# A change to a kernel

A Trainium2 kernel in raw Bass. Each change is traced through the code before it is run; then its result is given, and at the end why.

## The inputs

From the reference program:

~~~python
D_MODEL = 1024
BATCH = 1
SEQ = 128
DEPTH = 1
DEC_BATCH = 1
DEC_SEQ = 512
PAST_LEN = 128
GRID_W = 64
D_SSM = D_MODEL // 2
SSM_CH = 16
N_SSM_GROUPS = D_SSM // SSM_CH
SSM_STATE = 64
D_CONV = D_MODEL // 2
CONV_HEADS = 8
CONV_WIDTH = 3
D_MIX = D_SSM + D_CONV
D_IN = D_SSM + 3 * D_CONV
N_MOD = 6
PEER_HEADS = 8
PEER_NKEYS = 128
PEER_TOPK = 16
PEER_DQ = D_MODEL // 4
N_EXPERTS = PEER_NKEYS ** 2
TOKEN_BLOCK = 128
EPS = 1e-6
kernel_name = "hybrid_s5_shortconv_peer_diffusion_step"
~~~

The reference program's inputs, by name, type and shape:

~~~text
x_prompt: float32 [1, 128, 1024]
x_sample: float32 [1, 512, 1024]
state_ssm_re: float32 [1, 1, 2, 32, 64]
state_ssm_im: float32 [1, 1, 2, 32, 64]
c: float32 [1, 1024]
c_ctx: float32 [1024]
w_mod: float32 [1, 1024, 6144]
b_mod: float32 [1, 6144]
norm1_g: float32 [1, 1024]
norm2_g: float32 [1, 1024]
w_in: float32 [1, 1024, 2048]
lam_re: float32 [1, 2, 32, 64]
lam_im: float32 [1, 2, 32, 64]
log_dt: float32 [1, 2, 32]
b_re: float32 [1, 2, 32, 64, 16]
b_im: float32 [1, 2, 32, 64, 16]
c_re: float32 [1, 2, 32, 16, 64]
c_im: float32 [1, 2, 32, 16, 64]
d_skip: float32 [1, 512]
w_glu: float32 [1, 512, 512]
b_glu: float32 [1, 512]
conv_w: float32 [1, 3, 512]
conv_b: float32 [1, 512]
out_norm_g: float32 [1, 1024]
w_out: float32 [1, 1024, 1024]
w_query: float32 [1, 1024, 2048]
sub_keys: float32 [1, 2, 128, 128]
expert_u: float32 [1, 16384, 1024]
expert_v: float32 [1, 16384, 1024]
final_norm_g: float32 [1024]
~~~

## The kernel

This version passes the check below. Parts that the changes do not touch are left out, as marked.

~~~python
from contextlib import ExitStack
import concourse.bass as bass
from concourse import mybir
F32 = mybir.dt.float32
U32 = mybir.dt.uint32
I32 = mybir.dt.int32
ALU = mybir.AluOpType
ACT = mybir.ActivationFunctionType
AX = mybir.AxisListType
P = 128
D = 1024
KD = D // P
CTX = 128
# ... lines 14 to 18 left out
DC = D // 2
KS = DS // P
GC = 16
# ... lines 22 to 24 left out
Q = 8
NCC = CTX // Q
NCL = LAT // Q
NCH = NCC + NCL
NQ = 2 * NPAIR
NLAG = 2 * Q - 1
SEG = 16
NMOD = 6
NMT = NMOD * KD
MCH = 2
# ... lines 35 to 37 left out
DQ = 256
# ... lines 39 to 48 left out
COL_BMOD = 0
# ... lines 50 to 56 left out
NCOL = COL_OG + KD
# ... lines 58 to 67 left out
def build(nc, xT, condT, cols, w_mod, w_u, w_tiles, w_o, ssm, bc, dskip, skT, w_query, table, y_out, st_out, kfull):
    ctx = ExitStack()
    with ctx:
# ... lines 71 to 74 left out
        bank = [ctx.enter_context(nc.psum_tensor(f"bank{i}", [P, 512], F32)) for i in range(8)]
# ... lines 76 to 79 left out
        r2 = sb("r2", [P, 17408])
        def part(r, a, n):
            return r[:, a:a + n]
        hT = hT_r[:, :].rearrange("p (k t) -> p k t", k=KD)
        wms = [part(r2, 0, 2048), part(r2, 2048, 2048)] + [part(r1, 2048 * i, 2048) for i in range(4)] + [part(r1, 10496, 2048), part(r2, 13056, 2048)]
        wu = part(r2, 4096, 4096).rearrange("p (k m) -> p k m", k=KD)
        BP = [part(r, 0, 4096).rearrange("p (w q s c) -> p w q s c", w=4, q=8, s=Q) for r in (x_r, mix_r)]
        Bb = part(mix_r, 4096, 1024).rearrange("p (r q c) -> p r q c", r=2, q=NQ)
        dsk = part(x_r, 4096, 512)
        BPT = part(r1, 0, 8192).rearrange("p (q r n) -> p q r n", q=NQ, r=2)
        CP = part(r1, 8192, 9216).rearrange("p (r q j c) -> p r q j c", r=2, q=NQ, j=Q + 1)
# ... lines 91 to 97 stand in the diff
        sq = [part(r2, 16000, T), part(r2, 16640, T)]
        uT = part(r2, 12544, 2560).rearrange("p (s m c) -> p s m c", s=Q, m=KS)
        U = part(r2, 4096, NG * NCH).rearrange("p (g c) -> p g c", g=NG)
        Bd = part(r2, 15360, 2048).rearrange("p (r q c) -> p r q c", r=2, q=NQ)
        HH = part(r2, 8192, NCH * 64).rearrange("p (c r d q) -> p c r d q", c=NCH, r=2, d=2)
# ... lines 103 to 109 left out
        Hb = part(r1, 4096, 2048).rearrange("p (c r q) -> p c r q", c=NCL, r=2)
        Hbc = part(r1, 6144, 1024).rearrange("p (c r q) -> p c r q", c=TG, r=2)
        Yc = part(r1, 7168, 1024).rearrange("p (t x) -> p t x", t=Q)
        mixc = part(mix_r, 0, 1024).rearrange("p (k t) -> p k t", k=KD)
# ... lines 114 to 117 left out
        ccx = part(mix_r, 3584, 512).rearrange("p (k t) -> p k t", k=KS)
        cvx = part(mix_r, 4096, 512).rearrange("p (k t) -> p k t", k=KS)
        sqx = [part(mix_r, 4608, 512), part(mix_r, 3584, 512)]
        rcx = part(r2, 7680, 512)
# ... lines 122 to 124 left out
        wt = part(r2, 13312, 2048).rearrange("p (a k m) -> p a k m", a=2, k=KD)
        wtc = [part(x_r, 1024 * (i + 1), 1024).rearrange("p (k m) -> p k m", k=KD) for i in range(4)] + [wt[:, i, :, :] for i in range(2)]
# ... lines 127 to 129 left out
        woB = part(x_r, 1024, 4096).rearrange("p (m k c) -> p m k c", m=4, k=KD)
# ... lines 131 to 135 left out
        wqa = part(mix_r, 1024, 2048).rearrange("p (k m) -> p k m", k=KD)
# ... lines 137 to 153 left out
        ident = sb("ident", [P, P])
        ones = sb("ones", [P, P])
        headones = sb("headones", [P, P])
# ... lines 157 to 162 left out
        colv = sb("colv", [P, NCOL])
        condr = sb("condr", [P, KD, 2])
        cond = sb("cond", [P, KD, TG])
        modT = sb("modT", [P, NMT, 2])
        modrow = sb("modrow", [P, 2, MCH * P])
# ... lines 168 to 172 left out
        AR = sb("AR", [P, 2, NQ])
        AI = sb("AI", [P, 2, NQ])
        fin = sb("fin", [P, 2, NQ])
        sk = sb("sk", [P, 2, NKEY])
        eps_c = sb("eps_c", [P, 1])
        frs = sb("frs", [P, P])
        rsx = rnx = frs[:, :]
        small = sb("small", [P, 4])
# ... lines 181 to 195 left out
        ld_wob = sem("ld_wob")
        ld_xc = sem("ld_xc")
        ld_xl = sem("ld_xl")
        ld_wq0 = sem("ld_wq0")
        ld_wq = sem("ld_wq")
        wtg_in = sem("wtg_in")
# ... lines 202 to 205 left out
        mod_tr = sem("mod_tr")
        mod_free = sem("mod_free")
        mod_ready = sem("mod_ready")
        bp_ready = sem("bp_ready")
        bpt_mm = sem("bpt_mm")
        bpt_ev = sem("bpt_ev")
        cp_ready = sem("cp_ready")
        p9_ready = sem("p9_ready")
        bb_ready = sem("bb_ready")
        bd_ready = sem("bd_ready")
# ... lines 216 to 222 left out
        xs_ready = sem("xs_ready")
        h_ready = sem("h_ready")
        u_mm = sem("u_mm")
# ... lines 226 to 229 left out
        m_mm = sem("m_mm")
# ... lines 231 to 236 left out
        scan_lat = sem("scan_lat")
        hbc_ready = sem("hbc_ready")
        hb_ready = sem("hb_ready")
        zc_mm = sem("zc_mm")
        ccx_ev = sem("ccx_ev")
        chx_ev = sem("chx_ev")
        cvx_ev = sem("cvx_ev")
# ... lines 244 to 250 left out
        sqc_ready = sem("sqc_ready")
        sqc_used = sem("sqc_used")
        rms_c = sem("rms_c")
# ... lines 254 to 274 left out
        dve_seq = sem("dve_seq")
# ... lines 276 to 310 left out
        wtc_in = [sem(f"wtc_in{i}") for i in range(6)]
# ... lines 312 to 314 left out
        NALL = NBLK * HEADS
        NQC = 2 * HEADS
# ... lines 317 to 326 stand in the diff
        @block.sync
        def _(sp):
            w_mod_v = w_mod.rearrange("(k p) m -> p k m", p=P)
            def load_mod(n):
                if n >= 8:
                    sp.wait_ge(mod_mm, n - 7 if n < 10 else n - 1)
                slot = n if n < 8 else n % 2
# ... lines 334 to 341 stand in the diff
            for j in range(4):
                sp.dma_start(hT[:, 2 * j:2 * j + 2, :], xT[:, 2 * j:2 * j + 2, :]).then_inc(ld_x[j], 16)
# ... lines 344 to 347 left out
            sp.dma_start(dsk[0:NCH, :], dskip).then_inc(ld_dsk, 16)
# ... lines 349 to 351 left out
            sp.wait_ge(bpt_mm, 13)
            sp.dma_start(xtc, xT[:, :, 0:CTX]).then_inc(ld_xc, 16)
            sp.wait_ge(d_mm, 1)
            for q in range(4):
                load_conv_ctx(q)
# ... lines 357 to 381 stand in the diff
                if u == 1:
                    sp.wait_ge(yl_mm, 4)
# ... lines 384 to 388 left out
                sp.dma_start(wqb, w_query[:, :, h * DQ:(h + 1) * DQ]).then_inc(ld_wq, 16)
            def load_conv_lat(n):
                sp.wait_ge(zl_mm, 2 * n + 2 if n < 2 else n + 3)
                sp.dma_start(wt[:, n % 2, :, :], w_tiles[n]).then_inc(wtl_in[n % 2], 16)
            def load_out_lat(m):
                sp.wait_ge(zol_mm, m - 3)
                sp.dma_start(woA[:, m - 4, :, :], w_o[:, m, :, :]).then_inc(wol_in[m - 4], 16)
# ... lines 396 to 417 left out
        def _(pe):
            mm = nc.tensor.matmul
            turn = nc.tensor.transpose
            def mod_slab(n):
                stage, k = n // KD, n % KD
                slot = n if n < 8 else n % 2
                pe.wait_ge(wm_in[slot], 16 if n < 8 else ((n - 8) // 2 + 2) * 16)
                if k == 0 and stage:
                    pe.wait_ge(mod_free, 2 * stage)
                for h in range(2):
                    for a in range(4):
                        last = mm(bank[6 + h][TG * a:TG * a + TG, 0:CW], cond[:, k, :], wms[slot][:, (4 * h + a) * CW:(4 * h + a + 1) * CW],
                                  start=(k == 0), stop=(k == KD - 1))
                last.then_inc(mod_mm, 1)
            def mod_turn(stage):
# ... lines 433 to 441 stand in the diff
                mm(bank[4][:, :], ones[:, :], sq[k % 2][:, CTX:T], start=(k == 0), stop=(k == KD - 1))
                mm(bank[5][:, 0:CTX], ones[:, :], sq[k % 2][:, 0:CTX], start=(k == 0), stop=(k == KD - 1)).then_inc(sq_used, 1)
            pe.wait_ge(silu_done, 1)
            for n in range(KD):
# ... lines 446 to 452 stand in the diff
                    pe.wait_ge(bpt_ev, x - 1)
                else:
# ... lines 455 to 463 stand in the diff
                for m in range(KS):
                    last = mm(bank[m][:, :], wu[:, k, m * P:(m + 1) * P], hT[:, k, CTX:T], start=(k == 0), stop=(k == KD - 1))
                    if k == KD - 1:
                        last.then_inc(u_mm, 1)
            def u_select(a):
                for s in range(Q):
                    for j in range(4):
                        if a and s == 0:
                            pe.wait_ge(us_ev, j + 1)
                        row = slice(TG * j, TG * j + TG)
                        col32 = slice(s // 2 * TG, s // 2 * TG + TG)
# ... lines 475 to 505 stand in the diff
            turn_input(13)
# ... lines 507 to 517 stand in the diff
                    pe.wait_ge(s_ev, g - 1)
                for j in range(2):
                    q = 2 * g + j
                    for r in range(2):
                        for a in range(2):
# ... lines 523 to 530 stand in the diff
            for d in range(2):
# ... lines 532 to 542 left out
            for a in range(2):
# ... lines 544 to 552 left out
                last.then_inc(m_mm, 1)
            mod_slab(20)
            mod_slab(21)
            def conv_ctx(r):
# ... lines 557 to 571 stand in the diff
                for term in range(5):
                    r = (term - 1) // 2
                    for a in range(2):
                        for j in range(4):
                            g = 8 * j + 2 * i + a
                            pr = g // 2
# ... lines 578 to 584 left out
                            else:
                                last = mm(out[0:NCC], Hbc[half, 0:NCC, r, pr], CP[half, r, NPAIR + pr, 0:Q, :].rearrange("p j c -> p (j c)"),
# ... lines 587 to 601 stand in the diff
                for k in range(KS):
                    last = mm(bank[5][:, m * P:(m + 1) * P], wt[:, m // 2, (m % 2) * KS + k, :], gTc[:, k, :], start=(k == 0), stop=(k == KS - 1))
            last.then_inc(zgc_mm, 1)
            def y_lat(n, i):
                for term in range(5):
                    r = (term - 1) // 2
                    for a in range(2):
                        for h in range(2):
                            g = 8 * (2 * n + h) + 2 * i + a
                            pr = g // 2
                            half = slice(64 * a, 64 * a + 64)
                            out = bank[YBANK[n][a]][64 * h:64 * h + 64, i * P:(i + 1) * P]
                            if term == 0:
                                last = mm(out, U[:, g, NCC:NCH], M[:, g, :], start=True, stop=False)
                            elif term % 2:
                                last = mm(out, HH[half, NCC:NCH, r, 0, pr], CP[half, r, pr, 1:Q + 1, :].rearrange("p j c -> p (j c)"),
                                          start=False, stop=False)
                            else:
                                last = mm(out, Hb[half, :, r, pr], CP[half, r, NPAIR + pr, 0:Q, :].rearrange("p j c -> p (j c)"),
                                          start=False, stop=(term == 4))
                        if i == 3 and term == 4:
                            last.then_inc(yl_mm, 1)
            def out_ctx(first, ks, ready):
                pe.wait_ge(mixc_ready, ready)
                for m in range(KD):
                    w = (woA if m < 4 else woB)[:, m % 4, :, :]
                    for k in ks:
                        last = mm(bank[3 + m // 4][:, (m % 4) * P:(m % 4 + 1) * P], w[:, k, :], mixc[:, k, :],
# ... lines 630 to 642 stand in the diff
                pe.wait_ge(sqc_ready, 3 + h)
# ... lines 644 to 649 stand in the diff
                    pe.wait_ge(sc_ev, u)
                else:
                    pe.wait_ge(ld_wq0, 16)
# ... lines 653 to 703 left out
            def turn_hidden(b, tg):
                at = HID[b % 2][tg % 2]
# ... lines 706 to 736 left out
            def latent_front(n):
# ... lines 738 to 794 left out
                for m in {37: (0, 1), 38: (2, 3), 40: (4,), 42: (5,), 44: (6,), 46: (7,)}.get(n, ()):
# ... lines 796 to 798 left out
                    mm(bank[6][:, :], ones[:, :], sql[m % 2], start=(m == 0), stop=(m == KD - 1)).then_inc(sql_used, 1)
# ... lines 800 to 810 stand in the diff
            turn_y(0)
# ... lines 812 to 845 left out
        def _(act):
# ... lines 847 to 857 left out
            for k in range(KD):
# ... lines 859 to 861 left out
                A(sq[k % 2], hT[:, k, :], ACT.Square).then_inc(sq_ready, 1)
            act.wait_ge(sq_used, KD)
            A(rs[:, 0:CTX], bank[5][:, 0:CTX], ACT.Sqrt, scale=1.0 / D, bias=eps_c[:, 0:1])
            A(rs[:, CTX:T], bank[4][:, :], ACT.Sqrt, scale=1.0 / D, bias=eps_c[:, 0:1]).then_inc(rms_act, 2)
            def mod_rows(stage):
                for h in range(2):
                    act.wait_ge(mod_mm, KD * (stage + 1))
                    if stage:
                        act.wait_ge(mod_tr, 2 * stage - 1 + h)
                    A(modrow[:, h, :], bank[6 + h][:, 0:CW], ACT.Copy).then_inc(mod_row, 1)
            def modulate(shift, k, c, lo, hi):
# ... lines 873 to 910 stand in the diff
            A(dcol[:, :], bank[3][:, 0:4], ACT.Copy).then_inc(act_seq, 1)
# ... lines 912 to 917 left out
            act.wait_ge(bp_ready, 2)
            for g in range(16):
                d, pr = g // 8, (g % 8) * 2
                act.wait_ge(s_mm, g + 1)
                for r in range(2):
                    src = bank[4 + g % 2][:, 0:4 * NCH].rearrange("p (q r c) -> p c r q", q=2, r=2)[:, :, r, :]
                    if d == 0:
                        last = A(HH[:, 1:NCH, r, 0, pr:pr + 2], src[:, 0:NCH - 1, :], ACT.Copy)
                    else:
                        A(HH[:, NCC:0:-1, r, 1, pr:pr + 2], src[:, 0:NCC, :], ACT.Copy)
                        last = A(HH[:, NCH - 1:NCC:-1, r, 1, pr:pr + 2], src[:, NCC + 1:NCH, :], ACT.Copy)
                last.then_inc(s_ev, 1)
            for n in range(8):
# ... lines 931 to 960 stand in the diff
                  bank[YBANK[n][a]][:, :].rearrange("p (i t c) -> p t i c", i=4, t=Q), ACT.Gelu_apprx_tanh).then_inc(yl_gelu, 1)
            for h in range(2):
                act.wait_ge(x1c_ready, h + 1)
                act.wait_ge(sqc_used, 2 - h)
                A(sqx[h], xtc[:, 4 * h:4 * h + 4, :].rearrange("p k t -> p (k t)"), ACT.Square).then_inc(sqc_ready, 1)
            act.wait_ge(sqc_used, 3)
            A(rnx, bank[1][:, 0:P], ACT.Sqrt, scale=1.0 / D, bias=eps_c[:, 0:1]).then_inc(rms_c, 1)
            act.wait_ge(mod_ready, 2)
            act.wait_ge(xsc_ready, 1)
            for k in range(KD):
                modulate(3, k, 0, 0, CTX).then_inc(h_ready, 1)
            def take_q(u):
                act.wait_ge(q_mm, u + 1)
                A(qT.rearrange("p h t -> p (h t)"), bank[2][:, 0:DQ], ACT.Copy).then_inc(q_ev, 1)
            def take_scores(u):
# ... lines 976 to 978 left out
                A(sc.rearrange("p h t -> p (h t)"), bank[2][:, DQ:2 * DQ], ACT.Copy).then_inc(sc_ev, 1)
            def take_q_lat(u, h):
                act.wait_ge(lq_mm, 2 * (u - HEADS) + h + 1)
                A(qTl[:, h, :], bank[2 + h][:, :], ACT.Copy).then_inc(lq_ev, 1)
            def take_scores_lat(u):
# ... lines 984 to 987 left out
                A(sc.rearrange("p h t -> p (h t)"), bank[2][:, 0:DQ], ACT.Copy).then_inc(sc_ev, 1)
            def exps(t):
                act.wait_ge(cand_ready, t + 1)
                A(e16, top, ACT.Exp, bias=small[:, 0:1], accum_out=small[:, 1:2]).then_inc(exp_done, 1)
# ... lines 992 to 994 left out
            def take_hidden(b, tg):
# ... lines 996 to 998 left out
                at = HID[b % 2][tg % 2]
# ... lines 1000 to 1022 left out
            def latent_front(n):
                if 1 <= n < 5:
                    m = n - 1
                    act.wait_ge(zl_mm, m + 1)
                    A(mixl[:, m, :], bank[4 + m % 2][:, :], ACT.Sigmoid, bias=col(COL_BGLU + m)).then_inc(sgl_ev, 1)
# ... lines 1028 to 1030 left out
                if n == 8:
                    act.wait_ge(sql_used, 4)
                    A(rsl, bank[6][:, :], ACT.Sqrt, scale=1.0 / DS, bias=eps_c[:, 0:1]).then_inc(rms_l, 1)
                for i in range(KS):
                    c = 4 + 6 * i
                    if n == c + 2:
                        act.wait_ge(zl_mm, KS + 3 * i + 1)
                        act.wait_ge(cbl_ev if i else glul_ev, i if i else KS)
                        A(ccl, bank[4][:, :], ACT.Copy).then_inc(ccl_ev, 1)
# ... lines 1040 to 1042 left out
                    if n == c + 9:
                        act.wait_ge(sql_used, KS + 1 + i)
                        act.wait_ge(mixl_ready, 1 + i)
                        A(rsl, bank[6][:, :], ACT.Sqrt, scale=1.0 / (DC // 8), bias=eps_c[:, 0:1]).then_inc(rms_l, 1)
# ... lines 1047 to 1049 left out
                if n == 47:
                    act.wait_ge(sql_used, 2 * KD)
                    A(rsl, bank[6][:, :], ACT.Sqrt, scale=1.0 / D, bias=eps_c[:, 0:1]).then_inc(rms_l, 1)
                if 50 <= n < 53:
                    act.wait_ge(xsl_ready, n - 49)
                    for k in range(3 * (n - 50), min(3 * (n - 50) + 3, KD)):
# ... lines 1056 to 1063 stand in the diff
                    gelu_lat(n, a)
            take_hidden(0, 0)
# ... lines 1066 to 1107 left out
        def _(dve):
            V = nc.vector
            link = Chain(dve, dve_seq)
            tt, ts, stt = V.tensor_tensor, V.tensor_scalar, V.scalar_tensor_tensor
# ... lines 1112 to 1126 left out
            ts(sv[:, 4, :], sv[:, 4, :], PI_IN, -PI_IN, ALU.min, ALU.max).then_inc(ssm_dve, 1)
# ... lines 1128 to 1142 left out
                n *= 2
            link(*[V.tensor_copy(P9r[:, j, :, :], P9[:, Q - j, :, :]) for j in range(Q + 1)])
# ... lines 1145 to 1151 stand in the diff
            link(V.reciprocal(sv[:, 2, :], sv[:, 1, :]))
            im = P9[:, 1, 1, :]
# ... lines 1154 to 1162 left out
            V.tensor_copy(sv[:, 9, :], sv[:, 4, :]).then_inc(bb_ready, 1)
            dve.wait_ge(rms_act, 2)
            link(V.reciprocal(rs, rs))
            for k in range(KD):
                tt(hT[:, k, :], hT[:, k, :], rs, ALU.mult).then_inc(xs_ready, 1)
            def chunk_inputs(n):
                d, h = n // 2, n % 2
                if n >= 2:
# ... lines 1171 to 1199 stand in the diff
            ct = tv.rearrange("p (q j c) -> p q j c", q=4, j=Q + 1)
            for q4 in range(CP_POOL, NQ, 4):
                q = slice(q4, q4 + 4)
                J = Q + 1
                w = P9 if q4 < NPAIR else P9r
                pw = [w[:, :, r, q].rearrange("p s (q a) -> p q s a", a=1).broadcast_to([P, 4, J, GC]) for r in range(2)]
                cv = [bcs[:, 2 + r, q, :].rearrange("p q (a c) -> p q a c", a=1).broadcast_to([P, 4, J, GC]) for r in range(2)]
                o = [CP[:, r, q, :, :] for r in range(2)]
                link(tt(o[0], pw[0], cv[0], ALU.mult), tt(ct, pw[1], cv[1], ALU.mult))
# ... lines 1209 to 1216 stand in the diff
            n = 1
            while n < SEG:
                x, o = slice(n - 1, n), slice(n, 2 * n)
                xr, xi = (v[:, x, :].broadcast_to([P, n, NQ]) for v in (PR, PI))
# ... lines 1221 to 1225 left out
            def lag_blocks():
                zero = (Q - 1) * GC
                dst = Ksb[:, :, zero:zero + GC]
# ... lines 1229 to 1233 left out
                tt(dst, dst, dm[:, :, :], ALU.add).then_inc(k_ev, 1)
            NJ = NCH // SEG
            step_a = part(mix_r, 0, 64).rearrange("p (j r x) -> p j r x", j=1, r=2)
            step_b = part(mix_r, 64, 64).rearrange("p (j r x) -> p j r x", j=1, r=2)
            many_a = part(r2, 15360, 256).rearrange("p (j r x) -> p j r x", j=NJ - 1, r=2)
            many_b = part(r2, 15616, 256).rearrange("p (j r x) -> p j r x", j=NJ - 1, r=2)
            seg = HHs.rearrange("p (j i) r x -> p j i r x", i=SEG)
            def advance(prev, cur, ta, tb, re, im):
                link(tt(ta, prev, re, ALU.mult),
                     tt(tb[:, :, 0, :], prev[:, :, 1, :], im[:, :, 0, :], ALU.mult),
                     tt(tb[:, :, 1, :], prev[:, :, 0, :], im[:, :, 1, :], ALU.mult))
                link(tt(ta, ta, cur, ALU.add))
                return tt(cur, ta, tb, ALU.add)
            def spread(v, n):
                return v[:, :, :].rearrange("p (a r) x -> p a r x", a=1).broadcast_to([P, n, 2, NQ])
# ... lines 1249 to 1266 stand in the diff
            ccx1 = ccx.rearrange("p k t -> p (k t)")
            tt(ccx1, ccx1, bank[1][:, :], ALU.mult).then_inc(chx_ev, 1)
# ... lines 1269 to 1272 left out
            dve.wait_ge(zc_mm, 12)
            tt(mixc[:, KS:KD, :].rearrange("p k t -> p (k t)"), cvx.rearrange("p k t -> p (k t)"), bank[2][:, :], ALU.mult).then_inc(cvx_ev, 1)
            def enter_segment(j):
                s0 = j * SEG
                cur = HHs[:, s0:s0 + SEG, :, :]
                last = HHs[:, s0 - 1:s0, :, :].broadcast_to([P, SEG, 2, NQ])
                link(tt(seg_a, last, PR.rearrange("p i (a x) -> p i a x", a=1).broadcast_to([P, SEG, 2, NQ]), ALU.mult),
                     tt(seg_b[:, :, 0, :], last[:, :, 1, :], PI, ALU.mult), tt(seg_b[:, :, 1, :], last[:, :, 0, :], PI, ALU.mult))
# ... lines 1281 to 1288 stand in the diff
            dve.wait_ge(cvx_ev, 1)
            for m in range(KS):
                last = stt(mixc[:, KS + m, :], mixc[:, KS + m, :], col(COL_OG + KS + m), rcx[:, m * P:(m + 1) * P], ALU.mult, ALU.mult)
# ... lines 1292 to 1305 stand in the diff
                for j in range(4):
# ... lines 1307 to 1320 stand in the diff
                    dve.wait_ge(sc_ev, t + 1)
                    dve.nop(nofuse=True)
                b, h8 = t // HEADS, t % HEADS
                src = sc if t < NQC else scst[:, h8, b - 2, :].rearrange("p (h n) -> p h n", h=2)
# ... lines 1325 to 1476 left out
        def _(pool):
            G_ = nc.gpsimd
# ... lines 1479 to 1487 left out
            G_.iota(iota[:, :], [[1, TOPK]], base=0, channel_multiplier=0, allow_small_or_imprecise_dtypes=True).then_inc(consts, 1)
            link(G_.memset(esel, 0.0), G_.tensor_tensor(diag16[:, :], fold[:, 0:GC], fold[:, GC:TG], ALU.add))
            for a in range(2):
# ... lines 1491 to 1496 stand in the diff
                q = slice(q4, q4 + 4)
                w = P9 if q4 < NPAIR else P9r
                J = Q + 1
                pw = [w[:, :, r, q].rearrange("p s (q a) -> p q s a", a=1).broadcast_to([P, 4, J, GC]) for r in range(2)]
# ... lines 1501 to 1504 left out
                link(T_(o[0], o[0], tp, ALU.subtract))
                link(T_(o[1], pw[0], cv[1], ALU.mult), T_(tp, pw[1], cv[0], ALU.mult))
# ... lines 1507 to 1518 stand in the diff
                pool.wait_ge(topk_done, G + 1)
# ... lines 1520 to 1544 left out
    out["w_tiles"] = np.concatenate([conv, glu.reshape(KS // 2, P, KD, P)], axis=0)
    out["w_o"] = tiles(a["w_out"][0]).transpose(1, 0, 2, 3)
# ... lines 1547 to 1575 left out
~~~

## The check

Each version is built for the chip and then run in the instruction-level simulator with its race detector on. The run must end, and the outputs must be finite and agree with the reference within bounds. A version can fail by a data race, a semaphore race, a deadlock, NaN or inf, wrong values, a read of memory that it has not written, or a refusal by the build. The simulator fills memory that was never written with NaN and refuses most reads of bytes that still belong to an earlier tile.

## Change 1, to the kernel above

~~~diff
--- before.py
+++ after.py
@@ -91,7 +91,6 @@
         bcs = part(r2, 8192, 2048).rearrange("p (v q c) -> p v q c", v=4, q=NQ)
         P9 = part(r2, 10240, 576).rearrange("p (j r q) -> p j r q", j=Q + 1, r=2)
         P9r = part(r2, 10816, 576).rearrange("p (j r q) -> p j r q", j=Q + 1, r=2)
-        P9n = part(r2, 15104, 256).rearrange("p (j q) -> p j q", j=Q)
         tp = part(r2, 11392, 576).rearrange("p (q j c) -> p q j c", q=4, j=Q + 1)
         tv = part(r2, 11968, 576)
         rs = part(r2, 15360, T)
@@ -317,10 +316,11 @@
         NCONV = 3 * KS
         ACC = [(0, 1), (6, 7)]
         HID = [((4, 5), (0, 1)), ((4, 5), (6, 7))]
+        WTC = [0, 1, 2, 3, 4, 5, 0, 1, 2, 3, 0, 1]
         YBANK = [(6, 7), (0, 5)]
         MBANK = [(0, 1, 4, 5), (2, 3, 4, 5)]
         HID_AT = {3: (0,), 4: (1,), 5: (2,), 6: (3,), 7: ()}
-        CP_POOL = 8
+        CP_POOL = 4
         CW = MCH * P
         OUT_BANK = [4, 5, 7]
         block = ctx.enter_context(nc.Block())
@@ -334,8 +334,8 @@
                 sp.dma_start(wms[slot], w_mod_v[:, n % KD, n // KD * 2048:(n // KD + 1) * 2048]).then_inc(wm_in[slot], 16)
             def load_conv_ctx(q):
                 if q >= 6:
-                    sp.wait_ge(zc_mm, q - 5)
-                sp.dma_start(wtc[q % 6], w_tiles[3 * (q % 4) + q // 4]).then_inc(wtc_in[q % 6], 16)
+                    sp.wait_ge(zc_mm, (1, 2, 3, 4, 7, 8)[q - 6])
+                sp.dma_start(wtc[WTC[q]], w_tiles[3 * (q % 4) + q // 4]).then_inc(wtc_in[WTC[q]], 16)
             sp.dma_start(condr[:, :, :], condT).then_inc(ld_cond, 16)
             sp.dma_start(colv[:, :], cols).then_inc(ld_cond, 16)
             sp.dma_start(ssmv[:, :, :], ssm).then_inc(ld_ssm, 16)
@@ -357,25 +357,25 @@
             sp.wait_ge(us_mm, 2)
             for q in range(4, 6):
                 load_conv_ctx(q)
-            for n in range(18, 22):
+            for n in range(18, 24):
                 load_mod(n)
             for q in range(6, 10):
                 load_conv_ctx(q)
-            for n in range(22, 24):
-                load_mod(n)
+            sp.wait_ge(m_mm, 2)
+            sp.dma_start(wqa, w_query[:, :, 0:DQ]).then_inc(ld_wq0, 16)
+            sp.wait_ge(zc_mm, 6)
+            for j in range(2):
+                sp.dma_start(wt[:, j, :, :], w_tiles[NCONV + j]).then_inc(wtg_in, 16)
             for q in range(10, 12):
                 load_conv_ctx(q)
             sp.wait_ge(zc_mm, 10)
-            sp.dma_start(woB, w_o[:, 4:8, :, :]).then_inc(ld_wob, 16)
+            sp.dma_start(woB[:, 2:4, :, :], w_o[:, 6:8, :, :]).then_inc(ld_wob, 16)
             sp.wait_ge(zc_mm, 12)
-            for j in range(2):
-                sp.dma_start(wt[:, j, :, :], w_tiles[NCONV + j]).then_inc(wtg_in, 16)
+            sp.dma_start(woB[:, 0:2, :, :], w_o[:, 4:6, :, :]).then_inc(ld_wob, 16)
             sp.wait_ge(mod_mm, 24)
             sp.dma_start(woA, w_o[:, 0:4, :, :]).then_inc(ld_woa, 16)
             sp.wait_ge(scan_ctx, 1)
             sp.dma_start(st_out, fin[:, :, :]).then_inc(st_dma, 16)
-            sp.wait_ge(m_mm, 2)
-            sp.dma_start(wqa, w_query[:, :, 0:DQ]).then_inc(ld_wq0, 16)
             sp.wait_ge(zoc_mm, 2)
             sp.dma_start(xtl, xT[:, :, CTX:T]).then_inc(ld_xl, 16)
             def load_query(u):
@@ -433,9 +433,12 @@
                 for h in range(2):
                     pe.wait_ge(mod_row, 2 * stage + h + 1)
                     sel = ident[:, :].rearrange("p (a c) -> p a c", c=TG)[:, :, 0:2]
+                    at = COL_BMOD + 16 * stage + 8 * h
+                    out = bank[6 + h][:, CW:CW + 16]
                     for m in range(MCH):
-                        last = mm(bank[6 + h][:, CW + m * 8:CW + m * 8 + 8], modrow[:, h, m * P:(m + 1) * P], sel, start=True, stop=True)
-                    last.then_inc(mod_tr, 1)
+                        mm(out[:, m * 8:m * 8 + 8], modrow[:, h, m * P:(m + 1) * P], sel, start=(m == 0), stop=False, skip_group_check=True)
+                    bias = colv[:, at:at + 8].rearrange("p (a m c) -> p m a c", m=MCH, c=1).broadcast_to([P, MCH, 4, 2])
+                    mm(out, ident[:, :], bias, start=False, stop=True, skip_group_check=True).then_inc(mod_tr, 1)
             pe.wait_ge(consts, 1)
             for k in range(KD):
                 pe.wait_ge(sq_ready, k + 1)
@@ -446,7 +449,7 @@
                 mod_slab(n)
             mod_turn(0)
             def turn_input(e):
-                x = e if e < 10 else e + 1
+                x = e if e < 8 else e + 1
                 if e % 4 == 0:
                     pe.wait_ge(bp_ready, e // 4 + 1)
                 if x >= 2:
@@ -455,9 +458,8 @@
                     pe.wait_ge(rms_act, 2)
                 q0 = 2 * (e % 4)
                 for j in range(4):
-                    for w in range(2):
-                        src = BP[e // 4 % 2][:, 2 * (j % 2) + w, q0 + j // 2, :, :].rearrange("p s c -> p (s c)")
-                        last = mm(bank[4 + x % 2][:, j * P:(j + 1) * P], src, ident[:, :], start=(w == 0), stop=(w == 1))
+                    src = BP[e // 4 % 2][:, j % 2, q0 + j // 2, :, :].rearrange("p s c -> p (s c)")
+                    last = turn(bank[4 + x % 2][:, j * P:(j + 1) * P], src, ident[:, :])
                 last.then_inc(bpt_mm, 1)
             def u_lat(k):
                 pe.wait_ge(h_ready, k + 1)
@@ -475,31 +477,24 @@
                         last = mm(bank[j][col32, 0:KS * NCH], esel[row, a, s % 2, :], uT[row, s, :, :].rearrange("p m c -> p (m c)"),
                                   start=(s % 2 == 0), stop=(s % 2 == 1))
                 last.then_inc(us_mm, 1)
-            for e in range(4):
-                turn_input(e)
             pe.wait_ge(ld_wu, 16)
             for k in range(KD):
                 u_lat(k)
                 mod_slab(KD + k)
-                if k == 1:
-                    turn_input(4)
-                    turn_input(5)
-                if k == 3:
-                    turn_input(6)
-                    turn_input(7)
-                if k == 5:
-                    turn_input(8)
-                    turn_input(9)
-            pe.wait_ge(bpt_ev, 9)
+                if k in (1, 4):
+                    for e in range(4):
+                        turn_input((0 if k == 1 else 4) + e)
+            pe.wait_ge(bpt_ev, 7)
             for m in range(KS):
                 for k in range(KD):
                     last = mm(bank[4][:, m * P:(m + 1) * P], wu[:, k, m * P:(m + 1) * P], hT[:, k, 0:CTX], start=(k == 0), stop=(k == KD - 1))
             last.then_inc(bpt_mm, 1)
-            turn_input(10)
-            turn_input(11)
+            mod_turn(1)
+            for e in range(8, 12):
+                turn_input(e)
             pe.wait_ge(ld_dsk, 16)
             pe.wait_ge(u_ev, KS)
-            pe.wait_ge(bpt_ev, 11)
+            pe.wait_ge(bpt_ev, 9)
             pe.wait_ge(esel_ready, 1)
             u_select(0)
             turn_input(12)
@@ -507,11 +502,11 @@
             u_select(1)
             turn_input(14)
             turn_input(15)
-            mod_turn(1)
             pe.wait_ge(us_ev, 8)
             for gq in range(4):
                 last = mm(bank[3][:, gq:gq + 1], dsk[0:NCH, gq * P:(gq + 1) * P], ident[0:NCH, 0:1], start=True, stop=True)
             last.then_inc(d_mm, 1)
+            mod_slab(16)
             pe.wait_ge(bpt_ev, 17)
             for g in range(16):
                 if g >= 2:
@@ -523,8 +518,8 @@
                             last = mm(bank[4 + g % 2][64 * a:64 * a + 64, (2 * j + r) * NCH:(2 * j + r + 1) * NCH],
                                       BPT[:, q, r, 64 * a:64 * a + 64], U[:, 2 * (q % NPAIR) + a, :], start=True, stop=True)
                 last.then_inc(s_mm, 1)
-            mod_slab(16)
-            mod_slab(17)
+                if g == 7:
+                    mod_slab(17)
             pe.wait_ge(bd_ready, 1)
             pe.wait_ge(cp_ready, 2)
             pe.wait_ge(dm_ready, 1)
@@ -557,15 +552,10 @@
                 pe.wait_ge(m_ev, (1, 2, 5)[r])
                 for i in range(4):
                     q = 4 * r + i
-                    pe.wait_ge(wtc_in[q % 6], (q // 6 + 1) * 16)
+                    pe.wait_ge(wtc_in[WTC[q]], WTC[:q + 1].count(WTC[q]) * 16)
                     for k in range(KD):
-                        last = mm(bank[r][:, i * P:(i + 1) * P], wtc[q % 6][:, k, :], hT[:, k, 0:CTX], start=(k == 0), stop=(k == KD - 1))
+                        last = mm(bank[r][:, i * P:(i + 1) * P], wtc[WTC[q]][:, k, :], hT[:, k, 0:CTX], start=(k == 0), stop=(k == KD - 1))
                     last.then_inc(zc_mm, 1)
-            conv_ctx(0)
-            mod_slab(22)
-            mod_slab(23)
-            conv_ctx(1)
-            conv_ctx(2)
             pe.wait_ge(m_ev, 8)
             pe.wait_ge(hbc_ready, 1)
             for i in range(4):
@@ -587,15 +577,17 @@
                                           start=False, stop=(term == 4))
                         if i == 3 and term == 4:
                             last.then_inc(yc_mm, 1)
-            mod_turn(2)
-            pe.wait_ge(ccx_ev, 1)
-            pe.wait_ge(sqc_ready, 1)
-            mm(bank[0][:, :], headones[:, :], sqx[1], start=True, stop=True).then_inc(sqc_used, 1)
+            conv_ctx(0)
             pe.wait_ge(yc_gelu, 2)
             for t in range(Q):
                 last = turn(bank[3 + t // 4][:, (t % 4) * P:(t % 4 + 1) * P], Yc[:, t, :], ident[:, :])
                 if t % 4 == 3:
                     last.then_inc(gtc_mm, 1)
+            mod_slab(22)
+            mod_slab(23)
+            conv_ctx(1)
+            mod_turn(2)
+            conv_ctx(2)
             pe.wait_ge(wtg_in, 32)
             pe.wait_ge(gtc_ev, 2)
             for m in range(KS):
@@ -630,13 +622,16 @@
                                   start=first and m % 4 == 0 and k == ks[0], stop=not first and k == ks[-1], skip_group_check=True)
                     if not first and m % 4 == 3:
                         last.then_inc(zoc_mm, 1)
+            pe.wait_ge(ccx_ev, 1)
+            pe.wait_ge(sqc_ready, 1)
+            mm(bank[0][:, :], headones[:, :], sqx[1], start=True, stop=True).then_inc(sqc_used, 1)
             pe.wait_ge(chx_ev, 1)
             pe.wait_ge(sqc_ready, 2)
             for m in range(KS):
                 last = mm(bank[1][:, 0:P], ones[:, :], sqx[0][:, m * P:(m + 1) * P], start=(m == 0), stop=(m == KS - 1))
             last.then_inc(sqc_used, 1)
             pe.wait_ge(ld_woa, 16)
-            pe.wait_ge(ld_wob, 16)
+            pe.wait_ge(ld_wob, 32)
             out_ctx(True, range(KS, KD), 1)
             out_ctx(False, range(KS), 2)
             for h in range(2):
@@ -644,6 +639,10 @@
                 for m in range(KS):
                     last = mm(bank[1][:, 0:P], ones[:, :], sqx[h][:, m * P:(m + 1) * P], start=(h == 0 and m == 0), stop=(h == 1 and m == KS - 1))
             last.then_inc(sqc_used, 1)
+            pe.wait_ge(hb_ready, 1)
+            pe.wait_ge(mod_free, 6)
+            for i in range(3):
+                y_lat(0, i)
             def query(u):
                 if u:
                     pe.wait_ge(ld_wq, 16 * u)
@@ -800,11 +799,9 @@
             pe.wait_ge(ld_sk, 16)
             query(0)
             scores(0)
-            pe.wait_ge(hb_ready, 1)
-            pe.wait_ge(mod_free, 6)
-            for n in range(2):
-                for i in range(4):
-                    y_lat(n, i)
+            y_lat(0, 3)
+            for i in range(4):
+                y_lat(1, i)
             spread_experts(0)
             turn_hidden(0, 0)
             turn_hidden(0, 1)
@@ -873,38 +870,41 @@
                 return A(hT[:, k, lo:hi], hT[:, k, lo:hi], ACT.Identity, scale=gs[:, k, c:c + 1],
                          bias=modT[:, shift * KD + k, c:c + 1])
             def take_input(e):
-                act.wait_ge(bpt_mm, (e if e < 10 else e + 1) + 1)
-                x = e if e < 10 else e + 1
+                act.wait_ge(bpt_mm, (e if e < 8 else e + 1) + 1)
+                x = e if e < 8 else e + 1
                 A(BPT[:, 2 * e:2 * e + 2, :, :].rearrange("p q r n -> p (q r n)"), bank[4 + x % 2][:, :], ACT.Copy).then_inc(bpt_ev, 1)
             def take_select(a):
                 act.wait_ge(us_mm, a + 1)
                 for j in range(4):
                     A(U[:, 2 * j + a::8, :], bank[j][:, 0:KS * NCH].rearrange("p (m c) -> p m c", m=KS), ACT.Copy).then_inc(us_ev, 1)
+            def mod_take(stage):
+                for h in range(2):
+                    at = 16 * stage + 8 * h
+                    act.wait_ge(mod_tr, 2 * stage + h + 1)
+                    A(modT[:, at:at + 8, :].rearrange("p (a m) c -> p a m c", m=MCH),
+                      bank[6 + h][:, CW:CW + 16].rearrange("p (m a c) -> p a m c", m=MCH, a=4), ACT.Copy).then_inc(mod_free, 1)
             mod_rows(0)
+            mod_take(0)
             act.wait_ge(mod_ready, 1)
             for k in range(KD):
                 act.wait_ge(xs_ready, k + 1)
                 modulate(0, k, 0, 0, CTX)
                 modulate(0, k, 1, CTX, T).then_inc(h_ready, 1)
-                if k < 4:
-                    take_input(k)
-                if k == 5:
-                    take_input(4)
-                    take_input(5)
-            for e in range(6, 10):
+            for e in range(8):
                 take_input(e)
             for m in range(KS):
                 act.wait_ge(u_mm, m + 1)
                 A(uT[:, :, m, NCC:NCH], bank[m][:, :].rearrange("p (c s) -> p s c", s=Q), ACT.Copy).then_inc(u_ev, 1)
-            act.wait_ge(bpt_mm, 11)
+            mod_rows(1)
+            act.wait_ge(bpt_mm, 9)
             A(uT[:, :, :, 0:NCC], bank[4][:, :].rearrange("p (m c s) -> p s m c", m=KS, s=Q), ACT.Copy).then_inc(bpt_ev, 1)
-            take_input(10)
-            take_input(11)
+            mod_take(1)
+            for e in range(8, 12):
+                take_input(e)
             take_select(0)
             take_input(12)
             take_input(13)
             take_select(1)
-            mod_rows(1)
             take_input(14)
             take_input(15)
             act.wait_ge(d_mm, 1)
@@ -931,30 +931,33 @@
                 a, j = n // 4, n % 4
                 act.wait_ge(m_mm, a + 1)
                 A(M[:, 2 * j + a::8, :], bank[MBANK[a][j]][:, :].rearrange("p (q x) -> p q x", q=4), ACT.Copy).then_inc(m_ev, 1)
-            act.wait_ge(zc_mm, 4)
-            A(ccx.rearrange("p k t -> p (k t)"), bank[0][:, :], ACT.Copy).then_inc(ccx_ev, 1)
-            mod_rows(2)
             act.wait_ge(scan_ctx, 1)
             A(Hbc[:, 0:NCC, :, :], HH[:, NCC - 1::-1, :, 1, :], ACT.Copy).then_inc(hbc_ready, 1)
-            act.wait_ge(cvx_ev, 1)
-            A(sqx[1], mixc[:, KS:KD, :].rearrange("p k t -> p (k t)"), ACT.Square).then_inc(sqc_ready, 1)
             for a in range(2):
                 act.wait_ge(yc_mm, a + 1)
                 A(Yc.rearrange("p t (i a c) -> p t i a c", i=4, a=2)[:, :, :, a, :],
                   bank[4 + a][:, :].rearrange("p (i t c) -> p t i c", i=4, t=Q), ACT.Gelu_apprx_tanh).then_inc(yc_gelu, 1)
+            act.wait_ge(zc_mm, 4)
+            A(ccx.rearrange("p k t -> p (k t)"), bank[0][:, :], ACT.Copy).then_inc(ccx_ev, 1)
             for h in range(2):
                 act.wait_ge(gtc_mm, h + 1)
                 A(gTc.rearrange("p j (c t) -> p t j c", t=Q)[:, 4 * h:4 * h + 4, :, :],
                   bank[3 + h][:, :].rearrange("p (t j c) -> p t j c", t=4, j=4)[:, :, :, 0:NCC], ACT.Copy).then_inc(gtc_ev, 1)
-            act.wait_ge(sqc_used, 1)
-            A(rcx, bank[0][:, :], ACT.Sqrt, scale=1.0 / (DC // 8), bias=eps_c[:, 0:1]).then_inc(rms_c, 1)
+            mod_rows(2)
+            mod_take(2)
             act.wait_ge(zgc_mm, 1)
             for m in range(KS):
                 A(mixc[:, m, :], bank[5][:, m * P:(m + 1) * P], ACT.Sigmoid, bias=col(COL_BGLU + m)).then_inc(sgc_ev, 1)
+            act.wait_ge(cvx_ev, 1)
+            A(sqx[1], mixc[:, KS:KD, :].rearrange("p k t -> p (k t)"), ACT.Square).then_inc(sqc_ready, 1)
+            act.wait_ge(sqc_used, 1)
+            A(rcx, bank[0][:, :], ACT.Sqrt, scale=1.0 / (DC // 8), bias=eps_c[:, 0:1]).then_inc(rms_c, 1)
             act.wait_ge(gluc_ev, 1)
             A(sqx[0], mixc[:, 0:KS, :].rearrange("p k t -> p (k t)"), ACT.Square).then_inc(sqc_ready, 1)
             act.wait_ge(sqc_used, 2)
             A(rsx, bank[1][:, 0:P], ACT.Sqrt, scale=1.0 / DS, bias=eps_c[:, 0:1]).then_inc(rms_c, 1)
+            act.wait_ge(scan_lat, 1)
+            A(Hb, HH[:, NCH - 1:NCC - 1:-1, :, 1, :], ACT.Copy).then_inc(hb_ready, 1)
             def gelu_lat(n, a):
                 act.wait_ge(yl_mm, 2 * n + a + 1)
                 A(Yl.rearrange("p t (n i a c) -> p t n i a c", n=2, i=4, a=2)[:, :, n, :, a, :],
@@ -1056,8 +1059,6 @@
                         modulate(3, k, 1, CTX, T).then_inc(h_ready, 1)
             take_q(0)
             take_scores(0)
-            act.wait_ge(scan_lat, 1)
-            A(Hb, HH[:, NCH - 1:NCC - 1:-1, :, 1, :], ACT.Copy).then_inc(hb_ready, 1)
             exps(0)
             for n in range(2):
                 for a in range(2):
@@ -1145,7 +1146,6 @@
             link(V.tensor_copy(AR[:, 0, :], P9[:, Q, 0, :]), V.tensor_copy(AR[:, 1, :], P9[:, Q, 0, :]),
                  V.tensor_copy(AI[:, 1, :], P9[:, Q, 1, :]), ts(AI[:, 0, :], P9[:, Q, 1, :], -1.0, None, ALU.mult))
             V.tensor_copy(sv[:, 11, :], sv[:, 3, :]).then_inc(p9_ready, 1)
-            link(ts(P9n, P9[:, 0:Q, 1, :], -1.0, None, ALU.mult))
             link(ts(sv[:, 0, :], P9[:, 1, 0, :], -1.0, None, ALU.add))
             link(tt(sv[:, 1, :], lre, lre, ALU.mult), tt(sv[:, 2, :], lim, lim, ALU.mult))
             link(tt(sv[:, 1, :], sv[:, 1, :], sv[:, 2, :], ALU.add))
@@ -1171,29 +1171,19 @@
                     dve.wait_ge(bpt_mm, 4 * (n - 1))
                 w = P9r[:, 1:Q + 1] if d == 0 else P9[:, 0:Q]
                 q = slice(d * NPAIR + 8 * h, d * NPAIR + 8 * h + 8)
-                pr, pi = (w[:, :, r, q].rearrange("p s (q a) -> p q s a", a=1).broadcast_to([P, 8, Q, GC]) for r in range(2))
-                ni = (P9n[:, ::-1, :] if d == 0 else P9n)[:, :, q].rearrange("p s (q a) -> p q s a", a=1).broadcast_to([P, 8, Q, GC])
-                br, bi = (Bb[:, r, q, :].rearrange("p q (a c) -> p q a c", a=1).broadcast_to([P, 8, Q, GC]) for r in range(2))
+                pw = [w[:, :, r, q].rearrange("p s (q a) -> p q s a", a=1).broadcast_to([P, 8, Q, GC]) for r in range(2)]
+                bb = [Bb[:, r, q, :].rearrange("p q (a c) -> p q a c", a=1).broadcast_to([P, 8, Q, GC]) for r in range(2)]
                 o = [BP[n % 2][:, w4, :, :, :] for w4 in range(4)]
-                tt(o[0], pr, br, ALU.mult)
-                tt(o[1], ni, bi, ALU.mult)
-                tt(o[2], pr, bi, ALU.mult)
-                tt(o[3], pi, br, ALU.mult).then_inc(bp_ready, 1)
-            def mod_take(stage):
-                for h in range(2):
-                    at = 16 * stage + 8 * h
-                    dve.wait_ge(mod_tr, 2 * stage + h + 1)
-                    src = bank[6 + h][:, CW:CW + 16].rearrange("p (m a c) -> p a m c", m=MCH, a=4)
-                    dst = modT[:, at:at + 8, :].rearrange("p (a m) c -> p a m c", m=MCH)
-                    bias = colv[:, COL_BMOD + at:COL_BMOD + at + 8].rearrange("p (a m c) -> p a m c", m=MCH, c=1).broadcast_to([P, 4, MCH, 2])
-                    tt(dst, src, bias, ALU.add).then_inc(mod_free, 1)
+                link(tt(o[0], pw[0], bb[0], ALU.mult), tt(o[2], pw[1], bb[1], ALU.mult),
+                     tt(o[1], pw[0], bb[1], ALU.mult), tt(o[3], pw[1], bb[0], ALU.mult))
+                tt(o[0], o[0], o[2], ALU.subtract)
+                tt(o[1], o[1], o[3], ALU.add).then_inc(bp_ready, 1)
             def gains(sc_at, g_at, takes):
                 dve.wait_ge(mod_free, takes)
                 g = colv[:, g_at:g_at + KD].rearrange("p (k a) -> p k a", a=1).broadcast_to([P, KD, 2])
                 stt(gs[:, :, :], modT[:, sc_at * KD:(sc_at + 1) * KD, :], 1.0, g, ALU.add, ALU.mult).then_inc(mod_ready, 1)
             dve.wait_ge(bb_ready, 1)
             chunk_inputs(0)
-            mod_take(0)
             gains(1, COL_N1, 2)
             for n in range(1, 4):
                 chunk_inputs(n)
@@ -1209,8 +1199,6 @@
                 link(tt(o[0], o[0], ct, ALU.subtract))
                 link(tt(o[1], pw[0], cv[1], ALU.mult), tt(ct, pw[1], cv[0], ALU.mult))
                 link(stt(o[1], o[1], -1.0, ct, ALU.mult, ALU.subtract))
-                if q4 == CP_POOL + 12:
-                    mod_take(1)
             V.tensor_copy(sv[:, 10, :], sv[:, 4, :]).then_inc(cp_ready, 1)
             dve.wait_ge(u_mm, KS)
             link(V.tensor_copy(PR[:, 0, :], AR[:, 0, :]), V.tensor_copy(PI[:, 0, :], AI[:, 1, :]))
@@ -1249,18 +1237,15 @@
             dve.wait_ge(s_ev, 16)
             link(V.tensor_copy(fin[:, :, :], HHs[:, NCC, :, :]))
             link(V.tensor_copy(HHs[:, NCC, :, :], ssmv[:, 3:5, :]), V.memset(HHs[:, 0, :, :], 0.0))
-            one = slice(0, 1)
             for i in range(1, NCC):
                 link(advance(HHs[:, i - 1:i, :, :], HHs[:, i:i + 1, :, :], step_a, step_b, spread(AR, 1), spread(AI, 1)))
                 if i == 4:
                     lag_blocks()
             advance(HHs[:, NCC - 1:NCC, :, :], fin[:, :, :].rearrange("p (a r) x -> p a r x", a=1), step_a, step_b,
                     spread(AR, 1), spread(AI, 1)).then_inc(scan_ctx, 1)
-            def latent_steps(lo, hi):
-                rest = slice(1, NJ)
-                for i in range(lo, hi):
-                    link(advance(seg[:, rest, i - 1, :, :], seg[:, rest, i, :, :], many_a, many_b,
-                                 spread(AR, NJ - 1), spread(AI, NJ - 1)))
+            rest = slice(1, NJ)
+            for i in range(1, SEG):
+                link(advance(seg[:, rest, i - 1, :, :], seg[:, rest, i, :, :], many_a, many_b, spread(AR, NJ - 1), spread(AI, NJ - 1)))
             cw = [[col(COL_CW + tap * KS + i) for i in range(KS)] for tap in range(3)]
             dve.wait_ge(ccx_ev, 1)
             dve.wait_ge(zc_mm, 8)
@@ -1281,8 +1266,7 @@
                 link(tt(seg_a, seg_a, cur, ALU.add))
                 link(tt(cur[:, :, 0, :], seg_a[:, :, 0, :], seg_b[:, :, 0, :], ALU.subtract),
                      tt(cur[:, :, 1, :], seg_a[:, :, 1, :], seg_b[:, :, 1, :], ALU.add))
-            latent_steps(1, 9)
-            mod_take(2)
+            enter_segment(2)
             gains(4, COL_N2, 6)
             dve.wait_ge(rms_c, 1)
             link(V.reciprocal(rcx, rcx))
@@ -1292,14 +1276,15 @@
             last.then_inc(mixc_ready, 1)
             dve.wait_ge(sgc_ev, KS)
             tt(mixc[:, 0:KS, :], mixc[:, 0:KS, :], gTc, ALU.mult).then_inc(gluc_ev, 1)
-            latent_steps(9, 11)
+            enter_segment(3)
             dve.wait_ge(rms_c, 2)
             link(V.reciprocal(rsx, rsx))
             dve.wait_ge(gluc_ev, 1)
             for m in range(KS):
                 last = stt(mixc[:, m, :], mixc[:, m, :], col(COL_OG + m), rsx, ALU.mult, ALU.mult)
             last.then_inc(mixc_ready, 1)
-            latent_steps(11, SEG)
+            enter_segment(4)
+            V.tensor_copy(small[:, 2:3], eps_c[:, :]).then_inc(scan_lat, 1)
             dve.wait_ge(ld_xc, 16)
             for h in range(2):
                 dve.wait_ge(zoc_mm, h + 1)
@@ -1307,14 +1292,10 @@
                     m = 4 * h + j
                     last = stt(xtc[:, m, :], bank[3 + h][:, j * P:(j + 1) * P], modT[:, 2 * KD + m, 0:1], xtc[:, m, :], ALU.mult, ALU.add)
                 last.then_inc(x1c_ready, 1)
-            enter_segment(2)
             dve.wait_ge(rms_c, 3)
             link(V.reciprocal(rnx, rnx))
             dve.wait_ge(x1c_ready, 2)
             tt(hT[:, :, 0:CTX], xtc, rnx.rearrange("p (a t) -> p a t", a=1).broadcast_to([P, KD, CTX]), ALU.mult).then_inc(xsc_ready, 1)
-            enter_segment(3)
-            enter_segment(4)
-            V.tensor_copy(small[:, 2:3], eps_c[:, :]).then_inc(scan_lat, 1)
             NT = 25
             def best_keys(cl, t):
                 if t < NQC:
@@ -1491,6 +1472,12 @@
                 for b in range(2):
                     last = G_.tensor_copy(esel[:, a, b, b * GC:(b + 1) * GC], fold[:, a * GC:(a + 1) * GC])
             last.then_inc(esel_ready, 1)
+            pool.wait_ge(bb_ready, 1)
+            pool.wait_ge(xs_ready, KD)
+            link(G_.memset(Bd, 0.0))
+            link(G_.tensor_copy(Bd[0:64, :, :, 0:GC], Bb[0:64, :, :, :]))
+            link(G_.tensor_copy(Bd[64:128, :, :, GC:2 * GC], Bb[64:128, :, :, :]))
+            pool.sem_inc(bd_ready, 1)
             pool.wait_ge(p9_ready, 1)
             pool.wait_ge(ld_bc, 16)
             for q4 in range(0, CP_POOL, 4):
@@ -1507,12 +1494,6 @@
                 link(T_(o[1], o[1], tp, ALU.add))
                 link(G_.tensor_scalar(o[1], o[1], -1.0, None, ALU.mult))
             pool.sem_inc(cp_ready, 1)
-            pool.wait_ge(bb_ready, 1)
-            pool.wait_ge(xs_ready, KD)
-            link(G_.memset(Bd, 0.0))
-            link(G_.tensor_copy(Bd[0:64, :, :, 0:GC], Bb[0:64, :, :, :]))
-            link(G_.tensor_copy(Bd[64:128, :, :, GC:2 * GC], Bb[64:128, :, :, :]))
-            pool.sem_inc(bd_ready, 1)
             pool.sem_inc(v_done, SLOTS)
             for G in range(NALL):
                 e = G % 2
~~~

### Trace

**Step 1. Hunks.**
- P9n (r2 15104..15360) goes.
- WTC slot table appears; CP_POOL 8 to 4.
- Sync: conv tiles use WTC; mod loads 18..23 together; wqa, wtg earlier; woB in two halves on ld_wob.
- PE: mod_turn adds the bias in banks 6/7; turn_input is one transpose with a shifted count; mod_turn(1), mod_slab(16), (17) move; y_ctx precedes conv_ctx; conv norm later; y_lat(0, 0..2) earlier.
- ACT: mod_take arrives; take_input, mod_rows, ccx, rcx and Hb move.
- DVE: chunk_inputs finishes its sums; mod_take leaves; latent scan and enter_segment move.
- Pool: Bd before CP.

**Step 2. P9n and chunk_inputs.** Each printed reader of P9n is deleted. Formerly PE summed o[0]+o[1] and o[2]+o[3]. Now o[0]=pr·br−pi·bi and o[1]=pr·bi+pi·br, and PE reads index `j % 2`. For j=0..3 this gives r=0,1,0,1 with q0, q0, q0+1, q0+1, which is the old column order. `link` covers the four products before the sums. The increment sits on the second sum, and VectorE is strict FIFO, so it follows the first. The sums match.

**Step 3. bpt counts.** e=0..7 give bpt_mm 1..8, the context product 9, e=8..15 give 10..17.
- chunk_inputs(2) waits for 4, chunk_inputs(3) for 8: exactly the readers of BP[0] and BP[1].
- e=8 has x=9, bank 5, and waits for bpt_ev 8, so e=7 is out. e=9 has x=10, bank 4, waits for 9, the context copy.
- The context product into bank 4 waits for `bpt_ev, 7`: e=6, its last tenant.
- u_select waits for `bpt_ev, 9`, the uT context copy. e=15 has x=16, so 17 remains the final count.
- Sync's `bpt_mm, 13` still means e=11, the last reader of BP[0].

**Step 4. Does the early part deadlock?** turn_input(2), inside k=1, waits for bpt_ev 1; ACT reaches take_input(0) after sixteen modulates, needing only xs_ready and mod_ready 1. mod_ready 1 needs mod_free 2, from mod_take(0), after mod_tr 2 from mod_turn(0), which waits for mod_row 2. That chain starts with mod_rows(0). turn_input(4) waits for bp_ready 2, and DVE does chunk_inputs(1) without waiting on PE. mod_turn(1) waits for mod_row 4; ACT gets there after eight take_inputs and u_mm 4, all issued earlier on PE. mod_slab(16) waits for mod_free 4, whose mod_take(1) needs mod_tr 4 and bpt_mm 9, both earlier on PE. No cycle.

**Step 5. Bias in PSUM.** Does a start flag wipe live sums? The Trainium skill says a start clears the bank's bits over the quadrants written. m=0 starts; m=1 finds cleared bits and overwrites columns 8..15; the identity product adds to all 16. The rows in columns 0:CW were already copied, since mod_row precedes. Bias order is (m, a, c), as mod_take reads it. `sel` already passed a three-dimensional moving operand to a flat output. Is colv in SBUF when PE reads it? PE follows silu_done and mod_row; the ACT wait on ld_cond is left out. Only 32 would cover both DMAs; condr itself shares that count, so a lower value would already be unsafe for it. Modslab of the next stage waits for `mod_free, 2 * stage`, after the copy.

**Step 6. Conv tile slots.** q=6..9 use slots 0..3 and wait for zc_mm 1..4, releasing q=0..3. q=10, 11 reuse slots 0, 1 after zc_mm 7, 8, which release q=6, 7. PE's count for q=10 is 3·16=48. wtg fills slots 4 and 5 after zc_mm 6, q=4 and 5 done. woB[2:4] lies on slots 2, 3, last read by q=8, 9, and waits for 10; woB[0:2] lies on slots 0, 1, read by q=10, 11, and waits for 12. PE waits for both halves, `ld_wob, 32`. Every release names the right reader.

**Step 7. Sync against PE.** load_mod(22), (23) wait for mod_mm 21, 22; slabs 20, 21 precede y_ctx and conv_ctx(0). Tiles 0..5 are already loaded, so conv_ctx(0) runs; q=6..9 follow. conv_ctx(1) needs q=4..7 only, and conv_ctx(2) needs q=8..11, the last issued after zc 8. The wait for zc_mm 6 blocks nothing that conv_ctx(1) needs. Progress holds.

**Step 8. wqa early.** It writes mix_r 1024..3072 after m_mm 2. BP[1] is dead since e=15. step_a and step_b are mix_r 0..128. Names on lines 114 to 117 are left out; among the printed ones none overlaps.

**Step 9. Context tail.** y_ctx uses banks 4, 5 after m_ev 8; hbc_ready follows scan_ctx, and ACT passes the M copies first. The transposes take banks 3, 4 after yc_gelu 2. ACT's ccx waits for zc_mm 4, issued before those transposes. mod_turn(2) waits for mod_row 6, which ACT reaches after gtc_ev 2 and mod_mm 24. The glu product uses bank 5 after yc_gelu 2. Then sqx: ACT's square waits for cvx_ev, from zc_mm 12. Bank 0 is released by ccx_ev, bank 1 by chx_ev. DVE goes enter_segment(2), mod_free 6, rms_c 1, sgc_ev, gluc, rms_c 2, scan_lat, with each ACT partner in the same order but for sgc_ev, which ACT raises before rms_c 1. out_ctx writes banks 3, 4 after gtc_ev 2. No cycle.

**Step 10. Scan moves.** All latent steps for segments 1..4 run (i=1..15) before enter_segment(2), so the recurrence is unaltered. Writes start at chunk 17, while y_ctx and Hbc read chunks 0..15. many_a, many_b occupy r2 15360..15872, inside Bd. PE's Bd reads must be over: lag_blocks, at i=4, combines the lag results before; its wait is on left-out lines. Its `k_ev` follows data that those products make, so its left-out wait likely covers those products. The homes of seg_a and seg_b are left out.

**Step 11. Hb and y_lat.** Hb (r1 4096..6144) is written after scan_lat, clear of Yc, Hbc and CP as printed. y_lat(0, 0..2) fills banks 6, 7 after mod_free 6, so the mod copies are out. Each i finishes its five terms before the next start, so cleared bits hurt no open sum. query and scores use bank 2 between. yl_mm still rises only at i=3.

**Step 12. Pool and CP.** Bd needs bb_ready and xs_ready KD, so rs and sq are read out. DVE now covers q4=4, writing CP offsets 576..1152 and 5184..5760, outside wms[6] (offset 2304..4352); Pool covers q4=0. Both feed cp_ready 2.

**Step 13. Weighing.** No fault is found on the printed lines. The riskiest new access is many_a over Bd right after scan_ctx, ordered by lag_blocks inside the context scan; next is the early wqa, closed by `sp.wait_ge(m_mm, 2)`. Left-out layouts keep some doubt. The forecast is a pass.

Verdict before the run: it passes the check (chance of passing: 80 in 100).

### Result

The version failed with a data race.

~~~text
RaceCondition: Single-core race (core 0)
WRITE(r2) without proper synchronization with prior op READ(r2) which is PE instruction #220, but this WRITE is only synchronized with PE instructions through #206.
Prior Instruction I-484 :  PE Matmult out=[dt.float32@bank4_set:[[512, 128], [1, 128]]] in=[dt.float32@hT_r_set+3200:[[5120, 128], [1, 128]], dt.float32@r2_set+6656:[[17408, 128], [1, 128]]] start_tensor_calc=False stop_tensor_calc=False tile_size=(128, 128) tile_position=(0, 0) 
Current Instruction I-6829 : DVE TensorCopy wait:S[u_mm]>=4 out=[dt.float32@r2_set+6656:[[17408, 128], [1, 32]]] in=[dt.float32@AR_set:[[64, 128], [1, 32]]]  update:S[dve_seq]++1
~~~

## Trying a fix

DVE's copy into `PR[:, 0, :]` writes r2 from 6656 after `u_mm` 4, PE #206. Eight matmuls of `mod_slab(15)` and the context product's first six make #220: m=0, k=5, reading `hT` at 5*640=3200 and `wu` at 4096+5*512=6656. That product increments `bpt_mm`, not `u_mm`. Previously `mod_take(1)` in DVE's CP loop waited for `mod_tr` 4, from a `mod_turn(1)` placed after `turn_input(15)`; moving the take to ACT removed that cover. The repair must order `PR` and `PI` after all `wu` reads. `bpt_mm` 9 would close the message. Count 17, `turn_input(15)`, also restores the old order against BP readers, since temporaries of the doubling loop stand on left-out lines. No other printed DVE write before `s_ev` 16 shows the slip.

~~~diff
--- before.py
+++ after.py
@@ -1201,5 +1201,5 @@
                 link(stt(o[1], o[1], -1.0, ct, ALU.mult, ALU.subtract))
             V.tensor_copy(sv[:, 10, :], sv[:, 4, :]).then_inc(cp_ready, 1)
-            dve.wait_ge(u_mm, KS)
+            dve.wait_ge(bpt_mm, 17)
             link(V.tensor_copy(PR[:, 0, :], AR[:, 0, :]), V.tensor_copy(PI[:, 0, :], AI[:, 1, :]))
             n = 1
~~~

Count 17 follows the context product on PE, so every `wu` read ends before `PR` is written, and it also follows the increments of `u_mm`. No cycle is added: by then DVE has issued all four chunks and its `cp_ready`, and `turn_input(15)` needs only those chunks, ACT, Pool's `esel_ready` and `ld_dsk`. The risk lies in second faults: the left-out homes of `seg_a` and `seg_b`, the early `wqa` load, and Pool's new order. Chance of passing: 77 in 100.

The patched version passed the check.

The pass confirms that a later PE count closes the race; the version was not run on a chip. `bpt_mm` 17 cures it but over-orders for the reported bytes: 9 covers every `wu` read, and 17 also holds PR's doubling behind `turn_input(8)` to `turn_input(15)`. The extra order rests on a guess at left-out temporaries; whether they need it cannot be told from the printed lines. In the forecast, the list that begins "needs only those chunks" is incomplete, so its "only" is false: PE also has `pe.wait_ge(ld_wu, 16)` and the `wm_in` waits.

## Why change 1 failed

The rule comes from the Trainium skill's overview: engines synchronize only through semaphores. Its TensorE page adds that matmuls complete in program order, so a PE count covers earlier PE reads but none issued after it. The DVE take's wait had protected these lines before the change. A chip could hand the product overwritten weights; whether timing lets it is not run.

The trace in hindsight. Step 1 noted on DVE that "mod_take leaves", and no step listed the waits that left with it. Step 4 followed `mod_tr` and `mod_free` only for deadlock. Step 3 checked the context product's bank and the reuse of BP, but not when its reads of `wu` end. No step visited the copy into PR, and Step 13 named two other accesses as the riskiest.

The unspoken assumption was that `u_mm` marks the end of all reading of `wu`. The printed code denies it: `u_lat` increments `u_mm`, and the context product reads `wu[:, k, m * P:(m + 1) * P]` afterwards. PR's address stands on a left-out line; the message gives it as r2 6656, inside `wu` (4096..8192). Even before the run, a wait on `u_mm` directly before PR's first write suggested storage that `u_lat` reads. Of the two SBUF operands of `u_lat`, `wu` is the likelier: no printed line reads it after the context product, and `U` already reuses its start at r2 4096. The deleted `if q4 == CP_POOL + 12:` pair was then the place to ask which later DVE writes relied on it.

The counts in Step 3 hold, including 9 for the context product. The patched version passed, so no second fault showed.

To carry over. When a block with semaphore waits is deleted or moves to another place or engine, take each later access on the engine it left and check that a remaining wait or an explicit drain, directly or through another engine, still orders it after every conflicting access it must wait for. For a write that includes the last reader of those bytes, not just an earlier one.
